# A change to a kernel

A Trainium2 kernel in raw Bass. Each change is traced through the code before it is run; then its result is given, and at the end why.

## The inputs

From the reference program:

~~~python
D_MODEL = 1024
BATCH = 1
SEQ = 128
DEPTH = 1
DEC_BATCH = 1
DEC_SEQ = 512
PAST_LEN = 128
GRID_W = 64
N_FOUR_GROUPS = 4
FOUR_GROUP = 128
FOUR_W = N_FOUR_GROUPS * FOUR_GROUP
N_HEADS = 4
HEAD_K = 128
HEAD_V = 128
HGRN_K_W = N_HEADS * HEAD_K
HGRN_V_W = N_HEADS * HEAD_V
D_FF = 2816
CHUNK = 32
N_MOD = 9
EPS = 1e-6
IN_COLS = FOUR_W + 3 * HGRN_K_W + 2 * HGRN_V_W + 2 * D_MODEL
kernel_name = "hybrid_fnet_hgrn2_macaron_diffusion_step"
_drawn_inputs = setup_inputs
def setup_inputs(seed: int = 0) -> dict:
    key = jax.random.key(seed)
    ks = jax.random.split(key, 17)
    n = jax.random.normal
    f32 = jnp.float32
    return {
        "x_prompt": n(ks[0], (BATCH, SEQ, D_MODEL), f32),
        "x_sample": n(ks[1], (DEC_BATCH, DEC_SEQ, D_MODEL), f32),
        "state_hgrn": 0.5 * n(ks[2], (DEC_BATCH, DEPTH, 2, N_HEADS, HEAD_K, HEAD_V), f32),
        "c": n(ks[3], (DEC_BATCH, D_MODEL), f32),
        "c_ctx": n(ks[4], (D_MODEL,), f32),
        "w_mod": 0.5 * D_MODEL ** -0.5 * n(ks[5], (DEPTH, D_MODEL, N_MOD * D_MODEL), f32),
        "b_mod": 0.01 * n(ks[6], (DEPTH, N_MOD * D_MODEL), f32),
        "norm_pre": 1.0 + 0.05 * n(ks[7], (DEPTH, 3, D_MODEL), f32),
        "norm_post": 1.0 + 0.05 * n(ks[8], (DEPTH, 3, D_MODEL), f32),
        "ffn_w_in": D_MODEL ** -0.5 * n(ks[9], (DEPTH, 2, D_MODEL, 2 * D_FF), f32),
        "ffn_w_out": D_FF ** -0.5 * n(ks[10], (DEPTH, 2, D_FF, D_MODEL), f32),
        "w_in": D_MODEL ** -0.5 * n(ks[11], (DEPTH, D_MODEL, IN_COLS), f32),
        "w_four": FOUR_W ** -0.5 * n(ks[12], (DEPTH, FOUR_W, D_MODEL), f32),
        "hgrn_gain": 1.0 + 0.05 * n(ks[13], (DEPTH, HGRN_V_W), f32),
        "w_hgrn": HGRN_V_W ** -0.5 * n(ks[14], (DEPTH, HGRN_V_W, D_MODEL), f32),
        "w_out": D_MODEL ** -0.5 * n(ks[15], (DEPTH, D_MODEL, D_MODEL), f32),
        "lb_logits": 0.5 * n(ks[16], (DEPTH + 1, 2, HGRN_K_W), f32),
    }
def setup_inputs(seed=0):
    import zlib
    import numpy as np
    out = dict(_drawn_inputs(seed))
    spreads = {}
    factors = {'state_hgrn': 8.0, 'norm_post': 3.451, 'hgrn_gain': 6.248}
    for name, (base, spread) in spreads.items():
        noise = np.random.default_rng([zlib.crc32(name.encode()), seed]).standard_normal(out[name].shape)
        drawn = base * np.exp(spread * noise) if base else spread * noise
        out[name] = __import__('jax').numpy.asarray(drawn.astype(out[name].dtype))
    for name, factor in factors.items():
        out[name] = (out[name] * factor).astype(out[name].dtype)
    return out
~~~

## The kernel

This version passes the check below. Parts that the changes do not touch are left out, as marked.

~~~python
import concourse.bass as bass
from concourse import mybir
P = 128
D = 1024
KT = D // P
CTX, LAT = 128, 512
T = CTX + LAT
HALF = T // 2
QT = T // 4
NCH = T // P
DFF = 2816
FT = DFF // P
# ... lines 13 to 20 left out
u8 = mybir.dt.uint8
ACT = mybir.ActivationFunctionType
# ... lines 23 to 45 stand in the diff
MOD_AFTER = [2, 3, 5]
EARLY_GATES = 3
# ... lines 48 to 59 left out
def plan():
    base, buf, free, order, need, fresh = {}, [], [], [], [], []
    held, landed = {}, {}
    for name, count, ring, again in STAGES:
        base[name] = len(buf)
# ... lines 65 to 83 left out
    base["end"] = len(buf)
    half = FT // 2
    for f in ("0", "1"):
        free[base[f"out{f}A"] + 3] = base[f"out{f}A"] - 1
        free[base[f"out{f}B"] + 1] = base[f"out{f}A"] + half + 5
        free[base[f"out{f}B"] + 2] = base[f"out{f}A"] + half + 9
    for n, k in ((0, 11), (2, 14), (4, 17), (6, 21), (7, 21)):
        free[base["vuA"] + n] = base["out0B"] + half + k // 2
# ... lines 92 to 102 stand in the diff
                       t_const, t_dft, t_mask, y_prompt, y_sample, new_state):
    BASE, BUF, FREE, ORDER, NEED, FRESH = plan()
# ... lines 105 to 108 left out
    def place(name, shape, dtype, at=None):
# ... lines 110 to 112 left out
        if at is None:
# ... lines 114 to 125 left out
    M32 = place("M32", [P, FT, T], fp32, at=mid_at)
    slab_at = [top[0] + 8192 * s for s in range(3)]
    top[0] += 3 * 8192
    TT = [place(f"TT{s}", [P, T], fp32) for s in (0, 1)]
# ... lines 130 to 148 left out
    def slab_buffer(name, at, row=P):
        step = KT * P * 4 if row == P else P * 4
        hi = place(f"{name}_hi", [P, KT, row], fp32r, at=at)
# ... lines 152 to 172 left out
    W = []
    for name, count, _, _ in STAGES:
# ... lines 175 to 220 left out
    T2, T1, T4 = combination("T2", FT), combination("T1", FT + 4), combination("T4", FT + 8)
    T3 = (Hhi[:, 0:KH, HALF:T], Hlo[:, 0:KH, HALF:T])
    T3_IN = [place(f"T3_in{f}", [P, KH, HALF], fp32, at=tile_at(n)) for f, n in enumerate((6, 14))]
    BSUM = [place(f"BSUM{f}", [P, KH, HALF], fp32, at=tile_at(n)) for f, n in enumerate((4, 20))]
    A_P1, A_U2 = TT[0][:, 0:HALF], TT[0][:, HALF:T]
    A_U3, A_C22 = TT[1][:, 0:HALF], TT[1][:, HALF:T]
    A_C12, A_C21 = TT[2][:, 0:HALF], TT[2][:, HALF:T]
# ... lines 228 to 246 left out
    def sem(name):
        if name not in sems:
            sems[name] = nc.alloc_semaphore(name)
        return sems[name]
    raw_full = [sem(f"raw_full{s}") for s in range(13)]
    hi_done, lo_done = sem("hi_done"), sem("lo_done")
    slab_done = sem("slab_done")
# ... lines 254 to 267 left out
    def y_need(b, t, blk):
        grp = int(t > 2)
        if t in (2, 4):
            return slab_done, BASE[out_stage(b, grp)] + (blk + 1) * out_slabs(b)
# ... lines 272 to 278 left out
    def level_ap(tensor, hd, first, tokens, h):
        base = tensor[:, 0, hd % 2, first:first + tokens]
        return bass.AP(base.tensor, base.offset,
# ... lines 282 to 291 stand in the diff
    S_AT = ring_entries()
    def seven_banks(f, p):
        if (f, p) == (0, 0):
            return [bank(n)[:, 0:HALF] for n in (4, 5, 0, 3)]
        sets = (((4, 2, 0, 3), (5, 2, 1, 3)), ((4, 5, 0, 1), (6, 7, 2, 3)))[f]
        return [bank(n)[:, 0:HALF] for n in sets[p % 2]]
# ... lines 298 to 307 left out
    def _(sp):
# ... lines 309 to 315 left out
        def load(i, k0, kn, src):
            if FREE[i] >= 0:
                sp.wait_ge(slab_done, FREE[i] + 1)
            sp.dma_start(W[i][2][:, k0:k0 + kn, :], src).then_inc(raw_full[BUF[i]], 16)
        def load_wide(i, w, k, first_col):
            if FREE[i] >= 0:
                sp.wait_ge(slab_done, FREE[i] + 1)
# ... lines 323 to 331 left out
        def load_pair(first, w, j):
            load(first, 0, KT, w[:, :, j * P:(j + 1) * P])
            load(first + 1, 0, KT, w[:, :, DFF + j * P:DFF + (j + 1) * P])
        def load_gains(b):
            sp.wait_ge(sem("g_out"), 16)
            sp.wait_ge(slab_done, BASE[OUT_A[b]] + (0 if b == 1 else 1))
# ... lines 338 to 365 left out
            load_mod(i)
# ... lines 367 to 378 stand in the diff
        wo0 = ffn_w_out[0, 0].rearrange("(k p) n -> p k n", p=P)
# ... lines 380 to 388 left out
        for hd in range(NH):
            for m, first_col in enumerate((W_IN_Q, W_IN_ZF, W_IN_ZB, W_IN_G)):
# ... lines 391 to 394 left out
        for m, (kind, n) in enumerate(MERGE):
# ... lines 396 to 402 left out
                load(i, 0, KT, wi[:, :, at:at + P])
# ... lines 404 to 413 stand in the diff
        for t in range(NCH - 1):
# ... lines 415 to 423 left out
    def _(pool):
        def subtract(i, k0, k1):
            hi, lo, full = W[i]
            return nc.gpsimd.tensor_tensor(lo[:, k0:k1, :], full[:, k0:k1, :], hi[:, k0:k1, :].bitcast(fp32),
                                           ALU.subtract)
        for i, half in FIRST_LO:
            pool.wait_ge(hi_done, i + 1)
            if half == 0 and i:
                pool.wait_ge(sem("h0_ready"), (1, KT // 2)[i - 1])
            subtract(i, 4 * half, 4 * half + 4).then_inc(sem("first_lo"), 1)
# ... lines 434 to 450 stand in the diff
            low(*(x[:, :, :] for x in s1)).then_inc(sem("seven_lo"), 1)
            pool.wait_ge(sem("seven_hi"), 7 * p + 5)
            low(*(x[:, 0:KH, :] for x in value)).then_inc(sem("seven_lo"), 1)
            pool.wait_ge(sem("seven_hi"), 7 * p + 6)
            low(*(x[:, KH:KT, :] for x in value)).then_inc(sem("seven_lo"), 1)
            pool.wait_ge(sem("seven_hi"), 7 * p + 7)
            low(*(x[:, :, :] for x in s4)).then_inc(sem("seven_lo"), 1)
        for n, i in enumerate(FRESH):
            if n < 3 or i in LO_DVE:
                continue
# ... lines 461 to 467 stand in the diff
                pool.wait_ge(sem("y_sum"), NCH)
            pool.wait_ge(hi_done, n + 1)
            for k in range(0, KT, step):
                m = subtract(i, k, k + step)
            m.then_inc(lo_done, 1)
    @block.tensor
    def _(pe):
        mm = nc.tensor.matmul
        def passes(i, hi, lo):
            return enumerate(((W[i][0], hi), (W[i][0], lo), (W[i][1], hi)))
        def slab_ready(i):
            n = ORDER[i]
            if FRESH[n] in LO_DVE:
                pe.wait_ge(sem("lo_dve"), LO_DVE.index(FRESH[n]) + 1)
            else:
                pe.wait_ge(lo_done, n + 1 - 3 - sum(1 for i in LO_DVE if i < FRESH[n]))
        def slab(i, outs, x, spans, k_of=range(KT), lead=True, tail=True):
            for n, k in enumerate(k_of):
                hi, lo = x[n]
# ... lines 487 to 495 left out
        def wide(i, hi, lo, k, tiles, bank_of, lead, tail, done=None, used_up=True):
# ... lines 497 to 507 left out
            if used_up:
                m.then_inc(slab_done, 1)
# ... lines 510 to 527 left out
        def mod_slab(w, i, first=False):
# ... lines 529 to 601 left out
        def mixer_out():
# ... lines 603 to 619 left out
            for t in GROUP[1]:
                for m in range(2 * n):
# ... lines 622 to 624 left out
                    if (t, m) in ((3, 3), (3, 7), (4, 5)):
# ... lines 626 to 632 stand in the diff
                    pe.wait_ge(sem("u3_done"), n)
                elif grp == 0:
                    pe.wait_ge(sem("hid_b"), n)
                    pe.wait_ge(sem("c21_done"), n)
                elif blk == 0:
                    pe.wait_ge(sem("hid_b"), n)
# ... lines 639 to 651 left out
        def product(out, w, x, add=False):
            for k in range(KH):
                for a, (wk, xk) in enumerate(((w[0], x[0]), (w[0], x[1]), (w[1], x[0]))):
                    m = mm(out, wk[:, k, :], xk[:, k, :], start=not add and k == 0 and a == 0,
                           stop=k == KH - 1 and a == 2, skip_group_check=add)
            return m
        def quadrant(x, k0, k1, c0=None, c1=None):
            if c0 is None:
# ... lines 660 to 662 left out
        b11, b21, b22 = quadrant(H, 0, KH, 0, HALF), quadrant(H, KH, KT, 0, HALF), quadrant(H, KH, KT, HALF, T)
        def seven_products(f, p):
            _, gate, value = seven_slabs(f, p)
# ... lines 666 to 695 stand in the diff
            pe.wait_ge(sem("seven_lo"), 5 * p + 3)
            pe.wait_ge(sem("u2_done"), p + 1)
            if first:
                pe.wait_ge(sem("t3_lo"), f + 1)
            product(y, quadrant(value, 0, KH), T3, True).then_inc(sem("product"), 1)
            pe.wait_ge(sem("seven_lo_dve"), 2 * p + 2)
            pe.wait_ge(sem("p1_copied"), p + 1)
            product(x, quadrant(gate, KH, KT), b21, True).then_inc(slab_done, 1)
            pe.wait_ge(sem("seven_lo"), 5 * p + 4)
            if first:
                pe.wait_ge(sem("t_lo"), 3 * f + 3)
            elif not (f and second):
                pe.wait_ge(sem("c21_done"), back)
            product(v, quadrant(value, KH, KT), T4).then_inc(slab_done, 1)
            pe.wait_ge(sem("seven_lo"), 5 * p + 5)
            pe.wait_ge(sem("c22_done"), p + 1)
            product(z, s4, b22, True).then_inc(sem("product"), 1)
        def first_slab(n, ks):
            pe.wait_ge(sem("first_lo"), FIRST_LO.index((n, ks[-1] // 4)) + 1)
            for k in ks:
                pe.wait_ge(sem("h0_ready"), k + 1)
                hi, lo = h_tiles[k]
# ... lines 718 to 721 left out
            if ks[-1] == KT - 1:
                m.then_inc(slab_done, 1)
# ... lines 724 to 731 left out
        def late_mods(n):
            if n in MOD_AFTER:
                late_mod(MOD_AFTER.index(n))
# ... lines 735 to 741 left out
        first_slab(2, (1, 2, 3))
# ... lines 743 to 749 stand in the diff
                slab(3, both(1), h_tiles, SPAN2).then_inc(slab_done, 1)
                late_mods(3)
            else:
                slab_ready(2 * j)
                pe.wait_ge(sem("gate_ready"), j)
                slab(2 * j, both(0), h_tiles, SPAN2).then_inc(slab_done, 1)
                late_mods(2 * j)
                slab_ready(2 * j + 1)
                pe.wait_ge(sem("hid_ready"), j)
# ... lines 759 to 765 stand in the diff
            if p == last_mod + 1:
# ... lines 767 to 773 left out
        for grp, stage in enumerate(("vuA", "vuB")):
            for m in range(8):
                blk, k = m // 4, 2 * (m % 4)
                if m == 0:
                    pe.wait_ge(sem("h_lo"), 3 if grp == 0 else NCH)
# ... lines 779 to 789 left out
        def quarter(i, pr, part):
# ... lines 791 to 794 left out
            if part == 3:
                m.then_inc(slab_done, 1)
# ... lines 797 to 808 left out
        def level(hd, lev):
            pe.wait_ge(sem("kx_ready"), 7 * hd + lev)
            pe.wait_ge(sem("q_done"), 8 * hd + lev)
            if lev == 1:
                if hd:
                    pe.wait_ge(sem("o_full"), hd)
                else:
                    pe.wait_ge(sem("h_lo"), NCH)
# ... lines 817 to 937 left out
        def branch(m, n):
# ... lines 939 to 950 left out
            slab(i, both(b), [(Ohi[k], Olo[k]) for k in range(NH)], SPAN2, range(NH, KT)).then_inc(slab_done, 1)
        for m, (kind, n) in enumerate(MERGE):
# ... lines 953 to 957 left out
            for part in range(4):
# ... lines 959 to 969 left out
                if m == 4 and part == 2:
# ... lines 971 to 977 stand in the diff
            for u in range(2):
                i = BASE["in1A"] + 2 * j + u
                slab_ready(i)
                if j == 1:
# ... lines 982 to 1000 stand in the diff
        last_slabs()
    @block.scalar
    def _(act):
        A = nc.scalar.activation
        prepared = [0]
        def next_hi():
# ... lines 1007 to 1009 left out
            A(W[i][0], W[i][2], ACT.Copy).then_inc(hi_done, 1)
        def after_slab(i, lag=1):
            act.wait_ge(slab_done, i + 1)
# ... lines 1013 to 1043 left out
        def mod_rows(slabs, rows):
            act.wait_ge(sem("mod_mm"), slabs)
            A(rows[:, :], PP[3][:, 0, :], ACT.Copy).then_inc(sem("modrow"), 1)
        def first_hi(k):
            act.wait_ge(sem("h0_32"), k + 1)
            A(Hhi[:, k, :], HL32[:, k, :], ACT.Copy).then_inc(sem("h0_hi"), 1)
# ... lines 1050 to 1081 left out
        def h_hi(b, t):
            act.wait_ge(sem("h_32"), b * NCH + t + 1)
            act.wait_ge(sem("h_32b"), b * NCH + t + 1)
            A(Hhi[:, :, tile_cols(t)], HL32[:, :, tile_cols(t)], ACT.Copy).then_inc(sem("h_hi"), 1)
# ... lines 1086 to 1092 left out
        def out_group(b, grp):
# ... lines 1094 to 1097 left out
            for m in range(2 * n if (b, grp) != (2, 1) else 2 * n - LAST):
                after_slab(i + m, 2 if grp else 1)
                if m == n - 1:
# ... lines 1101 to 1107 stand in the diff
                if grp == 1 and b == 2 and m in (0, 1, 2):
                    y_std(b, m)
            for t in GROUP[grp]:
                y_square(b, t, 1)
# ... lines 1112 to 1124 stand in the diff
                t, step = m // 6, m % 6
# ... lines 1126 to 1131 left out
                elif t < 3 and step == 5:
                    h_high_half(b, t)
                    h_hi(b, t)
        def mixer_boundary():
            i = BASE["woA"]
# ... lines 1137 to 1181 left out
        def gate_out(n, outs):
            if n:
                act.wait_ge(sem("hid_ready"), n)
            A(outs[0], outs[1], ACT.Silu).then_inc(sem("gate_ready"), 1)
        def late_rows(p):
# ... lines 1187 to 1189 left out
            if p == last_mod + 4:
                act.wait_ge(sem("g_T"), 1)
                A(GROW[:, :], PP[3][0:48, 1, 3 * P:4 * P], ACT.Copy).then_inc(sem("g_rows"), 1)
                act.wait_ge(sem("g_rows"), 1)
                act.dma_start(g_rows, GROW[:, :]).then_inc(sem("g_out"), 16)
        def gate_highs(f, p):
            i, gate, _ = seven_slabs(f, p)
            act.wait_ge(raw_full[BUF[i]], NEED[i])
            for k in (0, KH):
                A(gate[0][:, k:k + KH, :], gate[2][:, k:k + KH, :], ACT.Copy).then_inc(sem("seven_hi"), 1)
# ... lines 1200 to 1206 stand in the diff
            act.wait_ge(sem("s_made"), 4 * p + 3)
            A(value[0][:, 0:KH, :], value[2][:, 0:KH, :], ACT.Copy).then_inc(sem("seven_hi"), 1)
            act.wait_ge(raw_full[BUF[i + 1]], NEED[i + 1])
# ... lines 1210 to 1257 stand in the diff
            after_slab(2 * j + 1)
# ... lines 1259 to 1262 left out
        for grp, stage in enumerate(("vuA", "vuB")):
            for m in range(8):
# ... lines 1265 to 1267 left out
                if m % 4 == 3:
                    blk = m // 4
                    at = (0, 3)[blk] if grp == 0 else (0, 2)[blk] - 3
                    for t in GROUP[grp]:
                        A((VT, UT)[blk][:, t, :], bank(at + t), ACT.Copy).then_inc(sem("vu_out"), 1)
        heads = BASE["heads"]
        def evac_slab(h, m):
            i = heads + 4 * h + m
            act.wait_ge(slab_done, i + 1)
# ... lines 1277 to 1284 left out
        def level_keys(hd, lev):
# ... lines 1286 to 1293 left out
            A(KX[lev % 2][:, :].rearrange("p (b e c) -> p b e c", e=2, c=h), level_ap(KD, hd, 0, T, h),
              ACT.Copy).then_inc(sem("kx_ready"), 1)
# ... lines 1296 to 1312 left out
        def context_states(hd):
# ... lines 1314 to 1317 left out
            A(SO[:, :, :], PP[pr][:, :, 0:P], ACT.Copy).then_inc(sem("so_ready"), 1)
# ... lines 1319 to 1330 left out
        def positions_re(g):
# ... lines 1332 to 1334 left out
            A(VRI[:, 0, :], PP[1][:, 0, 0:NF], ACT.Copy).then_inc(sem("v_re"), 1)
        def channels_im(g):
            act.wait_ge(sem("yf_ready"), g + 1)
            A(VRI[:, 0, :], PP[1][:, 1, 0:NF], ACT.Copy).then_inc(sem("im_moved"), 1)
        load_states(0)
        for h in range(NH):
# ... lines 1341 to 1358 left out
            A(ATN[:, :, :], near(pair_of(h, 0)), ACT.Copy).then_inc(sem("at_start"), 1)
# ... lines 1360 to 1362 left out
        def gate_sigmoid(m, n, pr):
            act.wait_ge(slab_done, merge + m + 1)
# ... lines 1365 to 1373 left out
        def y_high(g):
            act.wait_ge(sem("y_four"), g + 1)
            A(Yhi[g][:, :], YF[:, g, :], ACT.Copy).then_inc(sem("y_hi"), 1)
        def o_high(hd):
            act.wait_ge(sem("o_full"), hd + 1)
            A(Ohi[hd][:, :], GT[:, hd, :], ACT.Copy).then_inc(sem("o_hi"), 1)
        def merged_hi(n):
            act.wait_ge(sem("mg_ready"), n + 1)
            A(MGhi[:, n, :], TT[2][:, :], ACT.Copy).then_inc(sem("mg_hi"), 1)
# ... lines 1383 to 1400 left out
        for m, (kind, n) in enumerate(MERGE):
# ... lines 1402 to 1407 left out
                gate_sigmoid(m, n, int(kind == "gb"))
# ... lines 1409 to 1426 stand in the diff
    @block.vector
    def _(dve):
        V = nc.vector
        chain = [0]
        def link(ins):
            chain[0] += 1
            ins.then_inc(sem("dve_chain"), 1)
            dve.wait_ge(sem("dve_chain"), chain[0])
        V.memset(S2[:, :, :], 0.0).then_inc(sem("s2_zero"), 1)
        V.memset(ones_d[:, :], 1.0 / D).then_inc(sem("ones_set"), 1)
        link(V.memset(SEL[:, :, :], 0.0))
# ... lines 1438 to 1446 left out
        V.tensor_tensor(LB[:, 2, :], VB[:, 12:20], LB[:, 0, :], ALU.subtract).then_inc(sem("lb_max"), 1)
# ... lines 1448 to 1482 left out
        for r in range(2):
# ... lines 1484 to 1488 left out
            for k in ks:
# ... lines 1490 to 1492 left out
                V.tensor_tensor(Hlo[:, k, :], HL32[:, k, :], Hhi[:, k, :].bitcast(fp32), ALU.subtract)\
                    .then_inc(sem("h0_ready"), 1)
# ... lines 1495 to 1499 left out
        def y_gain(b, t, blk):
            dve.wait_ge(sem("g_in"), 32 * (b + 1))
            dve.wait_ge(sem("y_ss"), y_seq(b, t, blk) + 1)
            V.tensor_tensor(YB[:, 4 * blk:4 * blk + 4, tile_cols(t)], quads(bank(y_bank(b, t, blk))),
                            gains_of(t)[:, 4 * blk:4 * blk + 4, :], ALU.mult).then_inc(sem("y_g"), 1)
# ... lines 1505 to 1508 left out
        def x_add(b, t):
# ... lines 1510 to 1512 left out
            V.scalar_tensor_tensor(quads(XTOK[:, t, :]), YB[:, :, tile_cols(t)], ST[:, 4, t:t + 1],
                                   quads(XTOK[:, t, :]), ALU.mult, ALU.add).then_inc(sem("x_new"), 1)
        def x_add_last():
# ... lines 1516 to 1518 left out
            for half in range(2):
                ks, cols = slice(4 * half, 4 * half + 4), slice(half * WIDE, half * WIDE + WIDE)
                V.scalar_tensor_tensor(quads(XTOK[:, 4, cols]), YB[:, ks, tile_cols(4)], ST[:, 4, 4:5],
                                       quads(XTOK[:, 4, cols]), ALU.mult, ALU.add).then_inc(sem("x_last"), 1)
# ... lines 1523 to 1533 left out
        def h_low(b, t):
            dve.wait_ge(sem("h_hi"), b * NCH + t + 1)
            V.tensor_tensor(Hlo[:, :, tile_cols(t)], HL32[:, :, tile_cols(t)], Hhi[:, :, tile_cols(t)].bitcast(fp32),
                            ALU.subtract).then_inc(sem("h_lo"), 1)
        def slab_low(stage, m):
            i = BASE[stage] + m
            assert i in LO_DVE
            hi, lo, full = W[i]
            dve.wait_ge(hi_done, ORDER[i] + 1)
            V.tensor_tensor(lo, full, hi.bitcast(fp32), ALU.subtract).then_inc(sem("lo_dve"), 1)
# ... lines 1544 to 1595 left out
        def whole(k0, c0, out):
# ... lines 1597 to 1607 stand in the diff
            V.tensor_tensor(T1[2][:, :, :], t3[:, :, :], bsum[:, :, :], ALU.subtract).then_inc(sem("t_made"), 1)
            dve.wait_ge(sem("t_made"), 4 * f + 1)
            link(whole(KH, HALF, bsum))
            V.tensor_tensor(T2[2][:, :, :], bsum[:, :, :], T1[2][:, :, :], ALU.subtract).then_inc(sem("t_made"), 1)
            V.tensor_tensor(t3[:, :, :], bsum[:, :, :], t3[:, :, :], ALU.subtract).then_inc(sem("t_made"), 1)
# ... lines 1613 to 1623 stand in the diff
            V.tensor_tensor(s1[2][:, :, :], a21, a22, ALU.add).then_inc(sem("s_made"), 1)
            if third:
                dve.wait_ge(sem("product"), 5 * (p - 2) + 5)
            dve.wait_ge(sem("s_made"), 4 * p + 1)
            V.tensor_tensor(s2[2][:, :, :], s1[2][:, :, :], a11, ALU.subtract).then_inc(sem("s_made"), 1)
            V.tensor_tensor(a21, a11, a21, ALU.subtract).then_inc(sem("s_made"), 1)
# ... lines 1630 to 1636 stand in the diff
            V.tensor_tensor(s4[2][:, :, :], gate[2][:, KH:KT, :], s2[2][:, :, :], ALU.subtract)\
                .then_inc(sem("s_made"), 1)
# ... lines 1639 to 1645 stand in the diff
                .then_inc(sem("seven_lo_dve"), 1)
# ... lines 1647 to 1663 stand in the diff
                .then_inc(sem("mid_split"), 1)
# ... lines 1665 to 1670 left out
            V.memset(LB[:, 0, 0:1], 0.0).then_inc(sem("mod_set"), 2)
# ... lines 1672 to 1681 stand in the diff
                dve.wait_ge(sem("product"), 5 * n + 2)
                if n:
                    dve.wait_ge(sem("c12_done"), n)
# ... lines 1685 to 1691 stand in the diff
                    whole_low(f, 0)
                dve.wait_ge(sem("product"), 5 * n + 4)
# ... lines 1694 to 1696 left out
                dve.wait_ge(sem("u3_done"), n + 1)
# ... lines 1698 to 1724 stand in the diff
            if j == 0:
                token_combinations(0)
            if j == 1:
                first_sums(0, 0)
                last_sum(0, 0)
                lows(0, 0)
# ... lines 1731 to 1743 left out
        def mix_tiles():
# ... lines 1745 to 1750 left out
            V.tensor_tensor(UT[:, 2, :], UM[:, 0, :], UM[:, 1, :], ALU.subtract).then_inc(sem("u_mixed"), 1)
# ... lines 1752 to 1757 left out
        def gated(h, m, dst):
# ... lines 1759 to 1761 left out
            V.tensor_tensor(two(dst), two(TT[0][:, :]), halves(0), ALU.mult).then_inc(sem("tt0_free"), 1)
# ... lines 1763 to 1777 left out
        def scale_queries(hd, lev):
# ... lines 1779 to 1793 left out
            V.tensor_tensor(tot[:, :, :, 0], tot[:, :, :, 0], tot[:, :, :, h], ALU.mult).then_inc(sem("f_done"), 1)
# ... lines 1795 to 1914 left out
        for m, (kind, n) in enumerate(MERGE):
# ... lines 1916 to 1918 left out
            dve.wait_ge(slab_done, BASE["merge"] + m + 1)
# ... lines 1920 to 1949 left out
                h_low(1, t - 1)
# ... lines 1951 to 1972 stand in the diff
_INS = ["x_prompt", "x_sample", "state_hgrn", "c", "c_ctx", "w_mod", "b_mod", "norm_pre", "norm_post", "ffn_w_in",
# ... lines 1974 to 2006 left out
~~~

## The check

Each version is built for the chip and then run in the instruction-level simulator with its race detector on. The run must end, and the outputs must be finite and agree with the reference within bounds. A version can fail by a data race, a semaphore race, a deadlock, NaN or inf, wrong values, a read of memory that it has not written, or a refusal by the build. The simulator fills memory that was never written with NaN and refuses most reads of bytes that still belong to an earlier tile.

## Change 1, to the kernel above

~~~diff
--- before.py
+++ after.py
@@ -23,23 +23,26 @@
 ALU = mybir.AluOpType
 GROUP = ((0, 1, 2), (3, 4))
 G_COLS = ((0, 384), (384, 640))
-EARLY_PAIRS = 3
-SEVEN = FT - EARLY_PAIRS
+EARLY = (3, 2)
+SEVEN = tuple(FT - e for e in EARLY)
+SEVEN_AT = (0, SEVEN[0])
+SEVEN_END = (SEVEN[0], SEVEN[0] + SEVEN[1])
+HIDDEN = (EARLY[0], EARLY[0] + EARLY[1], EARLY[0] + 2 * EARLY[1])
 KH = KT // 2
 SEVENTHS = ("in0s", "in1s")
 KEEP = [6, 7, 8, 9, 10]
 STAGES = [
-    ("in0", 2 * EARLY_PAIRS, [0, 1, 2, 11, 0, 1], False),
-    ("in0s", 2 * SEVEN, [12, 2, 0, 1], False),
+    ("in0", 2 * EARLY[0], [0, 1, 2, 11, 0, 1], False),
+    ("in0s", 2 * SEVEN[0], [12, 2, 0, 1], False),
     ("out0A", FT, [0, 1, 2, 3], False), ("out0B", FT, [2, 4, 5, 0, 1], False),
     ("vuA", 8, [6, 0, 7, 1, 8, 2, 9, 10], False), ("vuB", 8, [6, 0, 7, 1, 8, 2, 9, 10], True),
     ("heads", 4 * NH, [0, 1, 2], False),
     ("merge", 3 * KT, [1, 2, 0], False),
     ("woA", KT, KEEP[:3] + [1, 2, 0] + KEEP[3:], False),
     ("woB", KT, KEEP[:3] + [1, 2, 0] + KEEP[3:], True),
-    ("in1A", 2 * EARLY_PAIRS, KEEP[:2] + [1, 2, 0] + KEEP[2:3], False),
-    ("in1B", 2 * EARLY_PAIRS, KEEP[:2] + [1, 2, 0] + KEEP[2:3], True),
-    ("in1s", 2 * SEVEN, [12, 9] + [1, 2, 0, 12] * SEVEN, False),
+    ("in1A", 2 * EARLY[1], KEEP[:2] + [1, 2], False),
+    ("in1B", 2 * EARLY[1], KEEP[:2] + [1, 2], True),
+    ("in1s", 2 * SEVEN[1], [12, 9, 0, 8] + [1, 2, 12, 0] * SEVEN[1], False),
     ("out1A", FT, [1, 2, 0, 3], False), ("out1B", FT, [0, 4, 5, 1, 2], False),
 ]
 MOD_ROUNDS = ((0, 2), (1, 3))
@@ -92,11 +95,12 @@
     branch = base["merge"] + MERGE.index(("br", 3))
     for n, after in ((0, branch), (1, branch), (2, branch), (6, base["woA"] - 1), (7, base["woA"] - 1)):
         free[base["woA"] + n] = after
-    for n, after in ((0, base["woA"]), (1, base["woA"] + 1)) + ((5, base["in1A"] - 1),):
+    for n, after in ((0, base["woA"]), (1, base["woA"] + 1)):
         free[base["in1A"] + n] = after
     free[base["in0s"]] = 3
     free[base["in1s"]] = base["in1A"] - 1
     free[base["in1s"] + 1] = base["in1A"] - 1
+    free[base["in1s"] + 3] = base["in1A"] - 1
     return base, buf, free, order, need, fresh
 def hybrid_step_kernel(nc, x_prompt, x_sample, state_hgrn, c, c_ctx, w_mod, b_mod, norm_pre, norm_post,
                        ffn_w_in, ffn_w_out, w_in, w_four, hgrn_gain, w_hgrn, w_out, lb_logits,
@@ -282,10 +286,12 @@
                        [[4 * T, P], [2 * h, tokens // (2 * h)], [2 * T + h, 2], [1, h]])
     def early_bank(grp, j, u):
         return ((4, 0), (6, 2))[grp][j % 2] + u
+    def first_tokens(f):
+        return (T1, T2) if f else (T2, T1)
     def ring_entries():
         s1, s2, s4, spare_one = 0, 1, 2, 3
         entries = []
-        for _ in range(SEVEN):
+        for _ in range(max(SEVEN)):
             entries.append((RING[s1], RING[s2], RING[s4]))
             s1, s2, s4, spare_one = s2, spare_one, s1, s4
         return entries
@@ -367,12 +373,12 @@
         for n in (4, 5):
             load_in0(n)
         next_mod(2)
-        j = EARLY_PAIRS
+        j = EARLY[0]
         load(BASE["in0s"] + 1, 0, KT, w0[:, :, DFF + j * P:DFF + (j + 1) * P])
         sp.wait_ge(sem("mod_mm"), MOD_EARLY + 2)
         load(BASE["in0s"], 0, KT, w0[:, :, j * P:(j + 1) * P])
-        for p in range(1, SEVEN):
-            j = EARLY_PAIRS + p
+        for p in range(1, SEVEN[0]):
+            j = EARLY[0] + p
             load_pair(BASE["in0s"] + 2 * p, w0, j)
             if 2 + p < MOD_LATE:
                 next_mod(2 + p)
@@ -404,10 +410,10 @@
         wo = w_out[0].rearrange("(k p) n -> p k n", p=P)
         load_out(1, 0, wo)
         w1 = ffn_w_in[0, 1].rearrange("(k p) n -> p k n", p=P)
-        for j in range(EARLY_PAIRS):
+        for j in range(EARLY[1]):
             load_pair(BASE["in1A"] + 2 * j, w1, j)
-        for j in range(EARLY_PAIRS, FT):
-            load_pair(BASE["in1s"] + 2 * (j - EARLY_PAIRS), w1, j)
+        for j in range(EARLY[1], FT):
+            load_pair(BASE["in1s"] + 2 * (j - EARLY[1]), w1, j)
         wo1 = ffn_w_out[0, 1].rearrange("(k p) n -> p k n", p=P)
         load_out(2, 0, wo1)
         load_out(2, 1, wo1)
@@ -434,17 +440,18 @@
         def low(hi, lo, full):
             return nc.gpsimd.tensor_tensor(lo, full, hi.bitcast(fp32), ALU.subtract)
         def token_lows(f):
-            for n, x in enumerate((T2, T1)):
+            for n, x in enumerate(first_tokens(f)):
+                pool.wait_ge(sem("t_made"), 4 * f + (2, 3)[n])
                 pool.wait_ge(sem("t_hi"), 3 * f + n + 1)
                 low(*(y[:, :, :] for y in x)).then_inc(sem("t_lo"), 1)
         def seven_low(f, p):
             _, gate, value = seven_slabs(f, p)
             s1, _, s4 = S_AT[p]
-            p += f * SEVEN
+            p += SEVEN_AT[f]
             pool.wait_ge(sem("s_made"), 4 * p + 3)
             pool.wait_ge(sem("seven_hi"), 7 * p + 1)
             low(*(x[:, 0:KH, :] for x in gate)).then_inc(sem("seven_lo"), 1)
-            if p == f * SEVEN:
+            if p == SEVEN_AT[f]:
                 pool.wait_ge(sem("t_hi"), 3 * f + 3)
                 low(*(y[:, :, :] for y in T4)).then_inc(sem("t_lo"), 1)
             pool.wait_ge(sem("seven_hi"), 7 * p + 4)
@@ -461,7 +468,7 @@
             if i in (BASE["out0A"], BASE["out1A"]):
                 token_lows(int(i == BASE["out1A"]))
             if i in (BASE["out0A"], BASE["out1A"]):
-                for p in range(SEVEN):
+                for p in range(SEVEN[int(i == BASE["out1A"])]):
                     seven_low(int(i == BASE["out1A"]), p)
             step = 2 if BASE["heads"] <= i < BASE["merge"] + 2 * EARLY_GATES else 4
             if i == BASE["vuA"] + 2:
@@ -626,7 +633,7 @@
                         to_features(1, {(3, 3): 1, (3, 7): 2, (4, 5): 3}[t, m])
         def out_banks_free(b, grp, blk):
             if b != 1:
-                n = (b // 2 + 1) * SEVEN
+                n = SEVEN_END[b // 2]
                 if grp == 0 and blk == 0:
                     pe.wait_ge(sem("g_rows"), 1)
                     pe.wait_ge(sem("hid_a"), n)
@@ -666,30 +673,32 @@
             s1, s2, s4 = S_AT[p]
             x, y, z, v = seven_banks(f, p)
             first, second = p == 0, p == 1
-            p += f * SEVEN
+            p += SEVEN_AT[f]
             back = p - f
             pe.wait_ge(sem("seven_lo"), 5 * p + 1)
             if second and f:
-                pe.wait_ge(sem("hid_ready"), 3 * EARLY_PAIRS)
+                pe.wait_ge(sem("hid_ready"), HIDDEN[2])
             elif second:
                 pe.wait_ge(sem("u3_done"), 1)
             elif not first and not second:
                 pe.wait_ge(sem("hid_a"), p - 1)
+            if first and f:
+                pe.wait_ge(sem("gate_ready"), HIDDEN[1])
             product(x, quadrant(gate, 0, KH), b11).then_inc(sem("product"), 1)
             pe.wait_ge(sem("seven_lo_dve"), 2 * p + 1)
             if first:
-                pe.wait_ge(sem("t_lo"), 3 * f + 1)
+                pe.wait_ge(sem("t_lo"), 3 * f + first_tokens(f).index(T2) + 1)
                 if f:
-                    pe.wait_ge(sem("hid_ready"), 2 * EARLY_PAIRS)
+                    pe.wait_ge(sem("hid_ready"), HIDDEN[1])
             elif second and not f:
-                pe.wait_ge(sem("hid_ready"), EARLY_PAIRS)
+                pe.wait_ge(sem("hid_ready"), EARLY[0])
             elif not second:
                 pe.wait_ge(sem("u3_done"), back)
             product(y, s2, T2).then_inc(sem("product"), 1)
             pe.wait_ge(sem("seven_lo"), 5 * p + 2)
             if first:
                 pe.wait_ge(sem("t_lo"), 3 * f + 2)
-                pe.wait_ge(sem("hid_ready"), (1 + f) * EARLY_PAIRS)
+                pe.wait_ge(sem("hid_ready"), HIDDEN[f])
             elif not second:
                 pe.wait_ge(sem("hid_b"), p - 1)
             product(z, s1, T1).then_inc(sem("product"), 1)
@@ -743,7 +752,7 @@
         for n in range(3):
             first_slab(n, range(KT // 2, KT))
         late_mods(2)
-        for j in range(1, EARLY_PAIRS):
+        for j in range(1, EARLY[0]):
             if j == 1:
                 slab_ready(3)
                 pe.wait_ge(sem("hid_ready"), 1)
@@ -759,7 +768,7 @@
                 slab(2 * j + 1, both(1), h_tiles, SPAN2).then_inc(slab_done, 1)
                 late_mods(2 * j + 1)
         last_mod = MOD_LATE - len(MOD_AFTER) - 1
-        for p in range(SEVEN):
+        for p in range(SEVEN[0]):
             seven_products(0, p)
             if p <= last_mod:
                 late_mod(len(MOD_AFTER) + p)
@@ -971,7 +980,7 @@
                     output_spread(last)
         mixer_out()
         pe.wait_ge(sem("h_lo"), NCH + 3)
-        for j in range(EARLY_PAIRS):
+        for j in range(EARLY[1]):
             if j == 0:
                 for done in ("y_ss", "y_g"):
                     pe.wait_ge(sem(done), y_seq(1, 2, 1) + 1)
@@ -982,19 +991,19 @@
                     for done in ("y_ss", "y_g"):
                         pe.wait_ge(sem(done), y_seq(1, 4, 1) + 1)
                 elif j > 1:
-                    pe.wait_ge(sem("hid_ready" if u else "gate_ready"), EARLY_PAIRS + j - 1)
+                    pe.wait_ge(sem("hid_ready" if u else "gate_ready"), HIDDEN[0] + j - 1)
                 slab(i, (bank(early_bank(0, j, u)),), h_tiles, (G_COLS[0],)).then_inc(slab_done, 1)
                 if (j, u) == (0, 1):
                     to_features(1, 4)
         pe.wait_ge(sem("h_lo"), 2 * NCH)
-        for j in range(EARLY_PAIRS):
+        for j in range(EARLY[1]):
             for u in range(2):
                 i = BASE["in1B"] + 2 * j + u
                 slab_ready(i)
                 if j > 1:
-                    pe.wait_ge(sem("hid_ready" if u else "gate_ready"), 2 * EARLY_PAIRS + j - 1)
+                    pe.wait_ge(sem("hid_ready" if u else "gate_ready"), HIDDEN[1] + j - 1)
                 slab(i, (bank(early_bank(1, j, u)),), h_tiles, (G_COLS[1],)).then_inc(slab_done, 1)
-        for p in range(SEVEN):
+        for p in range(SEVEN[1]):
             seven_products(1, p)
         out_group(2, 0, Mlo, Mhi, ("mid_split", FT))
         out_group(2, 1, Mlo, Mhi, None)
@@ -1101,7 +1110,8 @@
                     for t in GROUP[grp]:
                         y_square(b, t, 0)
                 if b != 1 and grp == 0:
-                    for j in range(EARLY_PAIRS + 2 * m + 3, min(FT, EARLY_PAIRS + 2 * m + 5)):
+                    e = EARLY[b // 2]
+                    for j in range(e + 2 * m + 3, min(FT, e + 2 * m + 5)):
                         whole_high(b // 2, j)
                 if grp == 1 and b < 2:
                     first_steps(b, m)
@@ -1112,13 +1122,13 @@
                 if (b, grp) == (2, 1):
                     y_std(b, t)
         def whole_high(f, j):
-            if j < EARLY_PAIRS:
-                act.wait_ge(sem("hid_ready"), (1 + 2 * f) * EARLY_PAIRS)
-                act.wait_ge(sem("product"), 5 * (f + 1) * SEVEN - 3)
+            if j < EARLY[f]:
+                act.wait_ge(sem("hid_ready"), HIDDEN[2 * f])
+                act.wait_ge(sem("product"), 5 * SEVEN_END[f] - 3)
             else:
-                act.wait_ge(sem("product"), 5 * (f + 1) * SEVEN)
-                act.wait_ge(sem("hid_a"), f * SEVEN + j - EARLY_PAIRS + 1)
-                act.wait_ge(sem("hid_b"), f * SEVEN + j - EARLY_PAIRS + 1)
+                act.wait_ge(sem("product"), 5 * SEVEN_END[f])
+                act.wait_ge(sem("hid_a"), SEVEN_AT[f] + j - EARLY[f] + 1)
+                act.wait_ge(sem("hid_b"), SEVEN_AT[f] + j - EARLY[f] + 1)
             A(Mlo[:, j, :], M32[:, j, :], ACT.Copy).then_inc(sem("whole_hi"), 1)
         def first_steps(b, m):
             if b == 0:
@@ -1200,7 +1210,7 @@
         def value_highs(f, p):
             i, _, value = seven_slabs(f, p)
             s1, s2, s4 = S_AT[p]
-            p += f * SEVEN
+            p += SEVEN_AT[f]
             act.wait_ge(sem("s_made"), 4 * p + 2)
             A(s2[0][:, :, :], s2[2][:, :, :], ACT.Copy).then_inc(sem("seven_hi"), 1)
             A(s1[0][:, :, :], s1[2][:, :, :], ACT.Copy).then_inc(sem("seven_hi"), 1)
@@ -1210,48 +1220,48 @@
             A(value[0][:, KH:KT, :], value[2][:, KH:KT, :], ACT.Copy).then_inc(sem("seven_hi"), 1)
             act.wait_ge(sem("s_made"), 4 * p + 4)
             A(s4[0][:, :, :], s4[2][:, :, :], ACT.Copy).then_inc(sem("seven_hi"), 1)
-        def token_highs(f):
-            act.wait_ge(sem("t_made"), 4 * f + 4)
-            for hi, _, whole in (T2, T1, T4):
-                A(hi[:, :, :], whole[:, :, :], ACT.Copy).then_inc(sem("t_hi"), 1)
+        def token_high(f, x):
+            act.wait_ge(sem("t_made"), 4 * f + (4 if f == 0 else 1 if x is T1 else 2 if x is T2 else 3))
+            A(x[0][:, :, :], x[2][:, :, :], ACT.Copy).then_inc(sem("t_hi"), 1)
         def second_gate(f, p):
-            act.wait_ge(sem("c12_done"), f * SEVEN + p + 1)
+            act.wait_ge(sem("c12_done"), SEVEN_AT[f] + p + 1)
             A(seven_banks(f, p)[2], A_C12, ACT.Silu).then_inc(sem("gate_b"), 1)
         def seven_gates(f):
             act.wait_ge(slab_done, BASE[SEVENTHS[f]])
             A(T3[0], T3_IN[f][:, :, :], ACT.Copy).then_inc(sem("t3_hi"), 1)
-            for p in range(SEVEN):
+            for p in range(SEVEN[f]):
                 i, _, _ = seven_slabs(f, p)
                 x = seven_banks(f, p)[0]
-                n = f * SEVEN + p
+                n = SEVEN_AT[f] + p
                 if p:
                     second_gate(f, p - 1)
                     act.wait_ge(sem("u3_done"), n)
                 else:
-                    act.wait_ge(sem("hid_ready"), (1 + 2 * f) * EARLY_PAIRS)
+                    act.wait_ge(sem("hid_ready"), HIDDEN[2 * f])
                 act.wait_ge(sem("product"), 5 * n + 1)
                 A(A_P1, x, ACT.Copy).then_inc(sem("p1_copied"), 1)
-                if p + 1 < SEVEN:
+                if p + 1 < SEVEN[f]:
                     gate_highs(f, p + 1)
                     value_highs(f, p + 1)
                 else:
-                    for j in range(EARLY_PAIRS):
+                    for j in range(EARLY[f]):
                         whole_high(f, j)
                 if f == 0:
                     late_rows(p)
                 act.wait_ge(slab_done, i + 1)
                 A(x, x, ACT.Silu).then_inc(sem("gate_a"), 1)
-                if p + 2 >= SEVEN:
+                if p + 2 >= SEVEN[f]:
                     after_slab(i)
                     after_slab(i + 1)
-            second_gate(f, SEVEN - 1)
-            for j in range(EARLY_PAIRS, EARLY_PAIRS + 3):
+            second_gate(f, SEVEN[f] - 1)
+            for j in range(EARLY[f], EARLY[f] + 3):
                 whole_high(f, j)
-        for j in range(EARLY_PAIRS):
+        for j in range(EARLY[0]):
             after_slab(2 * j)
             gate_out(j, (two(TT[0][:, :]), halves(2 if j == 1 else 0)))
             if j == 1:
-                token_highs(0)
+                for x in (T2, T1, T4):
+                    token_high(0, x)
             if j == 2:
                 gate_highs(0, 0)
                 value_highs(0, 0)
@@ -1409,18 +1419,20 @@
         mixer_boundary()
         for stage, grp in (("in1A", 0), ("in1B", 1)):
             c0, c1 = G_COLS[grp]
-            for j in range(EARLY_PAIRS):
-                n = (1 + grp) * EARLY_PAIRS + j
+            for j in range(EARLY[1]):
+                n = HIDDEN[grp] + j
                 after_slab(BASE[stage] + 2 * j)
                 gate_out(n, (TT[0][:, c0:c1], bank(early_bank(grp, j, 0))[:, 0:c1 - c0]))
                 if (grp, j) == (0, 0):
                     h_high_half(1, 4)
                     h_hi(1, 4)
+                if (grp, j) == (0, 1):
+                    token_high(1, T1)
+                    gate_highs(1, 0)
                 if (grp, j) == (1, 0):
-                    token_highs(1)
-                if (grp, j) == (1, 1):
-                    gate_highs(1, 0)
+                    token_high(1, T2)
                     value_highs(1, 0)
+                    token_high(1, T4)
         seven_gates(1)
         out_group(2, 0)
         out_group(2, 1)
@@ -1597,11 +1609,7 @@
             ks, cs = slice(k0, k0 + KH), slice(c0, c0 + HALF)
             return V.tensor_tensor(out[:, :, :], Hhi[:, ks, cs].bitcast(fp32), Hlo[:, ks, cs].bitcast(fp32), ALU.add)
         def token_combinations(f):
-            if f:
-                dve.wait_ge(sem("h_lo"), 2 * NCH)
-                dve.wait_ge(sem("h_hi"), 2 * NCH)
-            else:
-                dve.wait_ge(sem("h0_ready"), KT)
+            dve.wait_ge(sem("h0_ready"), KT)
             t3, bsum = T3_IN[f], BSUM[f]
             whole(0, 0, bsum)
             link(whole(0, HALF, t3))
@@ -1613,11 +1621,32 @@
             dve.wait_ge(sem("t_made"), 4 * f + 3)
             link(whole(KH, 0, bsum))
             V.tensor_tensor(T4[2][:, :, :], T2[2][:, :, :], bsum[:, :, :], ALU.subtract).then_inc(sem("t_made"), 1)
+        def second_tokens_first_half():
+            dve.wait_ge(slab_done, BASE["in1A"])
+            dve.wait_ge(sem("h_lo"), NCH + 3)
+            dve.wait_ge(sem("h_hi"), NCH + 3)
+            whole(0, 0, T1[2])
+            link(whole(KH, 0, T4[2]))
+        def second_tokens_t1_t2_t4():
+            t3, bsum = T3_IN[1], BSUM[1]
+            dve.wait_ge(sem("h_lo"), 2 * NCH)
+            dve.wait_ge(sem("h_hi"), 2 * NCH)
+            link(whole(0, HALF, t3))
+            V.tensor_tensor(T1[2][:, :, :], t3[:, :, :], T1[2][:, :, :], ALU.subtract).then_inc(sem("t_made"), 1)
+            whole(KH, HALF, bsum).then_inc(sem("b22_whole"), 1)
+            dve.wait_ge(sem("t_made"), 5)
+            dve.wait_ge(sem("b22_whole"), 1)
+            V.tensor_tensor(T2[2][:, :, :], bsum[:, :, :], T1[2][:, :, :], ALU.subtract).then_inc(sem("t_made"), 1)
+            dve.wait_ge(sem("t_made"), 6)
+            V.tensor_tensor(T4[2][:, :, :], T2[2][:, :, :], T4[2][:, :, :], ALU.subtract).then_inc(sem("t_made"), 1)
+        def second_tokens_t3():
+            t3, bsum = T3_IN[1], BSUM[1]
+            V.tensor_tensor(t3[:, :, :], bsum[:, :, :], t3[:, :, :], ALU.subtract).then_inc(sem("t_made"), 1)
         def first_sums(f, p):
             i, gate, value = seven_slabs(f, p)
             s1, s2, _ = S_AT[p]
             third = p > 1
-            p += f * SEVEN
+            p += SEVEN_AT[f]
             dve.wait_ge(raw_full[BUF[i]], NEED[i])
             dve.wait_ge(raw_full[BUF[i + 1]], NEED[i + 1])
             a11, a21, a22 = gate[2][:, 0:KH, :], value[2][:, 0:KH, :], value[2][:, KH:KT, :]
@@ -1630,7 +1659,7 @@
         def last_sum(f, p):
             i, gate, _ = seven_slabs(f, p)
             _, s2, s4 = S_AT[p]
-            p += f * SEVEN
+            p += SEVEN_AT[f]
             if p:
                 dve.wait_ge(sem("product"), 5 * (p - 1) + 3)
             dve.wait_ge(sem("s_made"), 4 * p + 2)
@@ -1639,7 +1668,7 @@
         def lows(f, p):
             _, gate, _ = seven_slabs(f, p)
             s2 = S_AT[p][1]
-            p += f * SEVEN
+            p += SEVEN_AT[f]
             dve.wait_ge(sem("s_made"), 4 * p + 4)
             dve.wait_ge(sem("seven_hi"), 7 * p + 3)
             V.tensor_tensor(s2[1][:, :, :], s2[2][:, :, :], s2[0][:, :, :].bitcast(fp32), ALU.subtract)\
@@ -1647,17 +1676,17 @@
             hi, lo, full = (y[:, KH:KT, :] for y in gate)
             V.tensor_tensor(lo, full, hi.bitcast(fp32), ALU.subtract).then_inc(sem("seven_lo_dve"), 1)
         def c12(f, p):
-            z, n = seven_banks(f, p)[2], f * SEVEN + p
+            z, n = seven_banks(f, p)[2], SEVEN_AT[f] + p
             dve.wait_ge(sem("product"), 5 * n + 5)
             dve.wait_ge(sem("u2_done"), n + 1)
             if n:
                 dve.wait_ge(sem("gate_b"), n)
             V.tensor_tensor(A_C12, A_U2, z, ALU.add).then_inc(sem("c12_done"), 1)
         def hidden_b(f, p):
-            z, n = seven_banks(f, p)[2], f * SEVEN + p
+            z, n = seven_banks(f, p)[2], SEVEN_AT[f] + p
             dve.wait_ge(sem("gate_b"), n + 1)
             dve.wait_ge(sem("c22_done"), n + 1)
-            V.tensor_tensor(M32[:, EARLY_PAIRS + p, HALF:T], z, A_C22, ALU.mult).then_inc(sem("hid_b"), 1)
+            V.tensor_tensor(M32[:, EARLY[f] + p, HALF:T], z, A_C22, ALU.mult).then_inc(sem("hid_b"), 1)
         def whole_low(f, j):
             dve.wait_ge(sem("whole_hi"), f * FT + j + 1)
             V.tensor_tensor(Mhi[:, j, :], M32[:, j, :], Mlo[:, j, :].bitcast(fp32), ALU.subtract)\
@@ -1672,10 +1701,10 @@
         def seven_sums(f):
             dve.wait_ge(sem("t3_hi"), f + 1)
             V.tensor_tensor(T3[1], T3_IN[f][:, :, :], T3[0].bitcast(fp32), ALU.subtract).then_inc(sem("t3_lo"), 1)
-            for p in range(SEVEN):
+            for p in range(SEVEN[f]):
                 i, _, _ = seven_slabs(f, p)
                 x, y, z, v = seven_banks(f, p)
-                n = f * SEVEN + p
+                n = SEVEN_AT[f] + p
                 if p:
                     c12(f, p - 1)
                 dve.wait_ge(sem("p1_copied"), n + 1)
@@ -1685,7 +1714,7 @@
                 V.tensor_tensor(A_U2, A_P1, y, ALU.add).then_inc(sem("u2_done"), 1)
                 if p:
                     hidden_b(f, p - 1)
-                if p + 1 < SEVEN:
+                if p + 1 < SEVEN[f]:
                     first_sums(f, p + 1)
                     last_sum(f, p + 1)
                 else:
@@ -1698,27 +1727,25 @@
                 if n:
                     dve.wait_ge(sem("hid_b"), n)
                 V.tensor_tensor(A_C22, A_U3, z, ALU.add).then_inc(sem("c22_done"), 1)
-                if p + 1 < SEVEN:
+                if p + 1 < SEVEN[f]:
                     lows(f, p + 1)
                 else:
-                    whole_low(f, 1)
-                    whole_low(f, 2)
+                    for j in range(1, EARLY[f]):
+                        whole_low(f, j)
                 dve.wait_ge(slab_done, i + 2)
                 if n:
                     dve.wait_ge(sem("hid_a"), n)
                 V.tensor_tensor(A_C21, A_U3, v, ALU.subtract).then_inc(sem("c21_done"), 1)
                 dve.wait_ge(sem("gate_a"), n + 1)
                 dve.wait_ge(sem("c21_done"), n + 1)
-                V.tensor_tensor(M32[:, EARLY_PAIRS + p, 0:HALF], x, A_C21, ALU.mult).then_inc(sem("hid_a"), 1)
+                V.tensor_tensor(M32[:, EARLY[f] + p, 0:HALF], x, A_C21, ALU.mult).then_inc(sem("hid_a"), 1)
                 if f == 0 and p == MOD_LATE - len(MOD_AFTER) + 1:
                     late_vectors()
-            for j in range(3, EARLY_PAIRS):
+            c12(f, SEVEN[f] - 1)
+            hidden_b(f, SEVEN[f] - 1)
+            for j in range(EARLY[f], FT):
                 whole_low(f, j)
-            c12(f, SEVEN - 1)
-            hidden_b(f, SEVEN - 1)
-            for j in range(EARLY_PAIRS, FT):
-                whole_low(f, j)
-        for j in range(EARLY_PAIRS):
+        for j in range(EARLY[0]):
             dve.wait_ge(slab_done, 2 * j + 2)
             dve.wait_ge(sem("gate_ready"), j + 1)
             V.tensor_tensor(two(M32[:, j, :]), two(TT[0][:, :]), halves(1), ALU.mult).then_inc(sem("hid_ready"), 1)
@@ -1951,22 +1978,22 @@
         def early_hidden(grp, j):
             c0, c1 = G_COLS[grp]
             dve.wait_ge(slab_done, BASE[("in1A", "in1B")[grp]] + 2 * j + 2)
-            n = (1 + grp) * EARLY_PAIRS + j
+            n = HIDDEN[grp] + j
             dve.wait_ge(sem("gate_ready"), n + 1)
             V.tensor_tensor(M32[:, j, c0:c1], TT[0][:, c0:c1], bank(early_bank(grp, j, 1))[:, 0:c1 - c0], ALU.mult)\
                 .then_inc(sem("hid_ready"), 1)
+        second_tokens_first_half()
         early_hidden(0, 0)
         h_affine(1, 4)
         h_low(1, 4)
         early_hidden(0, 1)
-        token_combinations(1)
-        early_hidden(0, 2)
+        second_tokens_t1_t2_t4()
         early_hidden(1, 0)
         first_sums(1, 0)
         last_sum(1, 0)
+        second_tokens_t3()
+        lows(1, 0)
         early_hidden(1, 1)
-        lows(1, 0)
-        early_hidden(1, 2)
         seven_sums(1)
         first_group(2)
     block_cm.__exit__(None, None, None)
~~~

### Trace

1. The hunks, in order.
- Constants: `EARLY = (3, 2)` gives SEVEN = (19, 20), SEVEN_AT = (0, 19), SEVEN_END = (19, 39), HIDDEN = (3, 5, 7). The in1A/in1B rings become bufs 6, 7, 1, 2. The in1s ring becomes 12, 9, 0, 8, then 1, 2, 12, 0 repeated.
- plan(): the FREE entry for in1A+5 goes and one for in1s+3 comes.
- `first_tokens`, `ring_entries`: token order for f=1, and 20 ring entries.
- Loads: loop bounds.
- Pool: `token_lows` gains a `t_made` wait; indices by SEVEN_AT.
- PE: thresholds on `hid_ready`, `gate_ready`, `t_lo`; loop bounds.
- ACT: `whole_high` thresholds; `token_highs(f)` becomes `token_high(f, x)` with lower `t_made` counts; `gate_highs(1, 0)` moves earlier; T1, T2 and T4 highs are spread out.
- DVE: `token_combinations(1)` becomes three functions, with the T3 part after `last_sum(1, 0)`; the `whole_low` loops and `early_hidden` list change.

2. Counts. `hid_ready` and `gate_ready` gain 3 in the first feed-forward, 2 in in1A and 2 in in1B, reaching 3, 5 and 7, which is HIDDEN. `product` rises five per p, so f=1 ends at 5*39 = 195; `whole_high` waits for 195, or 192 for early tiles. `whole_hi` is made FT times per f: j = 0..1, then 2..4 in `seven_gates(1)`, then from 5 in `out_group` (e+2m+3 = 5 at m=0). The DVE order 1, then 2..21 agrees, given j=0 in the left-out branch lines. Counts close.

3. Does the in1s ring overwrite a live slab? p=0 uses 12, 9; p=1 uses 0, 8; p=2 uses 1, 2; p=3 uses 12, 0; the last, p=19, uses 12, 0. Buf 8 was last a wo slab, and `free[base["in1s"] + 3] = base["in1A"] - 1` makes its load wait for every wo slab. Bufs 1 and 2 at p=2 follow in1B+2 and in1B+3; buf 12 at p=3 follows in1s+0. The default FREE computation is left out, but the old ring had the same kind of reuse. Whether buf 8 shares bytes with RING[3] rests on left-out lines.

4. PE waits for f=1. `product(x, ...)` at p=0 gets `gate_ready >= 5`, and y and z get `hid_ready >= 5`, freeing the in1A banks 4, 5, 0 and 1. Its x bank is 4 and y bank 5, z bank 0, v bank 1. At p=1 the bank of x is 6 and `hid_ready >= 7` covers in1B's last reader. T2 is second in `first_tokens(1)`, so `t_lo >= 3+2`; the z product also waits for 5, which covers T1 at 4. These close.

5. Deadlock between ACT and DVE around in1? ACT at (0,1): `gate_out(4)` needs `hid_ready >= 4` from `early_hidden(0, 0)`; `token_high(1, T1)` needs `t_made >= 5`, made after `early_hidden(0, 1)`, which needs only `gate_ready >= 5`, already given. At (1,0): `gate_out(5)` needs `hid_ready` 5; T2 needs `t_made` 6, made before `early_hidden(1, 0)`; `value_highs(1, 0)` needs `s_made` up to 4*19+4 = 80, made after it; T4 needs 7. DVE `lows(1, 0)` needs `seven_hi >= 7*19+3`, given by two gate highs and the s2 high. No cycle.

6. Token arithmetic. T1[2] receives b11 and T4[2] receives b21, linked. t3 = b12 is linked, T1 = b12 - b11, T2 = b22 - T1 after `t_made` 5 and `b22_whole`, T4 = T2 - b21 after `t_made` 6. The values match the old function. The first half reads columns 0..319, within tiles 0..2, covered by `h_lo >= NCH + 3`.

7. T3 remains. DVE: `V.tensor_tensor(t3[:, :, :], bsum[:, :, :], t3[:, :, :], ALU.subtract).then_inc(sem("t_made"), 1)`, in place in T3_IN[1], raising `t_made` from 7 to 8. Its reader is ACT in `seven_gates(1)`: `act.wait_ge(slab_done, BASE[SEVENTHS[f]])`, then `A(T3[0], T3_IN[f][:, :, :], ACT.Copy)`. Which wait orders the copy behind the subtraction? Before the change `token_highs(1)` waited for `t_made >= 8` on ACT. Now `4 * f + (4 if f == 0 else 1 if x is T1 else 2 if x is T2 else 3)` asks for 5, 6 and 7. Nothing printed on ACT waits for 8.

8. Could another wait stand in? The subtraction follows `last_sum(1, 0)` and precedes `lows(1, 0)` and `early_hidden(1, 1)` on DVE.
- `value_highs(1, 0)` waits for `s_made` 80, which `last_sum` posts, the instruction just before the subtraction.
- At (1,1), `gate_out(6)` waits for `hid_ready >= 6`, posted by `early_hidden(1, 0)`, before it.
- `slab_done >= BASE["in1s"]` counts PE slabs through in1B+3. In the in1B loop the wait on ACT or DVE work is under `if j > 1:`, never true for j in 0, 1. Slab readiness and `h_lo >= 2 * NCH` come earlier than T3.
- `hid_ready >= HIDDEN[2]` = 7 would follow the subtraction, but stands after the T3 copy, in the p=0 branch.
- The left-out part of `after_slab` prepares slab highs from `raw_full`; no printed line there names `t_made`.
So on printed lines the copy is unordered with the DVE write.

9. Does engine independence make this real? The Trainium skill's overview says that engines run their own streams in parallel and are ordered only through semaphores. DVE's subtraction covers 4*320 = 1280 fp32 per partition; meanwhile ACT finishes three or four highs and the gate. It may well end first in time, giving right values, but no semaphore edge says so. The later DVE `t3_lo` operation waits for `t3_hi`, too late for this pair. The suspicion stands: SBUF write on DVE against read on ACT over T3_IN[1].

10. For f=0, `token_high(0, x)` waits for 4 each time, so T3_IN[0] stays covered. The fault is particular to f=1.

11. Weighing. Counts, banks and queue order close. The possible aliases of buf 8 and of the early T1 and T4 wholes depend on left-out placements. The unordered pair on T3_IN[1] is present on every schedule, since the only wait with threshold 8 was removed. A race detector is forecast to report it before values are compared.

Verdict before the run: it fails with a data race (chance of passing: 8 in 100).

### Result

The version failed with a data race.

~~~text
RaceCondition: Single-core race (core 0)
READ(T3_in1_222) without proper synchronization with prior op WRITE(T3_in1_222) which is DVE instruction #806, but this READ is only synchronized with DVE instructions through #805.
Prior Instruction I-15361 : DVE TensorTensor out=[dt.float32@T3_in1_222_set:[[1280, 128], [1, 1280]]] in=[dt.float32@BSUM1_224_set:[[1280, 128], [1, 1280]], dt.float32@T3_in1_222_set:[[1280, 128], [1, 1280]]] op=AluOpType.subtract  update:S[t_made]++1
Current Instruction I-12944 : ACT Activation wait:S[slab_done]>=168 out=[dt.float32r@Hhi_50_set+320:[[5120, 128], [640, 4], [1, 320]]] in=[dt.float32@T3_in1_222_set:[[1280, 128], [1, 1280]], 0, 1, 0] func=ActivationFunctionType.Copy  update:S[t3_hi]++1
~~~

## Trying a fix

Steps 7 and 8 found this. DVE #806 is the subtraction into `T3_in1`, the eighth `t_made`. The ACT copy waits only for `slab_done` 168 and is ordered through DVE #805. The wait for 8, lost with `token_highs`, belongs before that copy.

~~~diff
--- before.py
+++ after.py
@@ -1229,4 +1229,5 @@
         def seven_gates(f):
             act.wait_ge(slab_done, BASE[SEVENTHS[f]])
+            act.wait_ge(sem("t_made"), 4 * f + 4)
             A(T3[0], T3_IN[f][:, :, :], ACT.Copy).then_inc(sem("t3_hi"), 1)
             for p in range(SEVEN[f]):
~~~

The wait asks for 4 when f is 0 and 8 when f is 1, exactly the totals DVE posts, so both copies follow their subtraction. No cycle appears: before the eighth post DVE needs `gate_ready` 6 and raw slabs, which ACT and the loads give earlier. What remains is a second fault later in the 20 products, likely only in placements such as buf 8, which rest on left-out lines. Chance of passing: 80 in 100.

The patched version passed the check.

The pass confirms that the wait for the eighth `t_made` orders the T3 copy behind the subtraction and that the check finds no second fault; the patched version was not run on a chip. It cures the fault. It gives up only the unordered overlap of the subtraction with the copy and with the ACT instructions queued behind it. Raising T4's threshold in `token_high` from 7 to 8 would also order the copy, but would hold T4's high back too. The forecast's doubt over buf 8 guessed at left-out placements.

## Why change 1 failed

The deciding rule is in the Trainium skill's overview: engines run in parallel, only semaphores order them, and unsynced access to one memory is a real hazard. Before the change, `token_highs(1)` put its `t_made` wait earlier on the same ACT queue, so every later ACT instruction, the T3 copy included, was covered. A chip could copy b12, the unsubtracted value, into T3; whether timing would show it was not run.

The trace in hindsight. Steps 7 and 8 decided it, by listing the ACT waits that remain and ruling out the substitutes.

Step 5 is false where it says `early_hidden(0, 1)` "needs only `gate_ready >= 5`": it also waits for `slab_done` at `BASE["in1A"]` + 4, which PE posts without needing T1, so no cycle follows. Step 2 is false where it puts j=0 in left-out lines: `whole_low(f, 0)` is printed, under the `else:` in `seven_sums`, and the order still agrees.

Step 9's "three or four highs" was a timing guess; the printed ACT highs behind `s_made` 80 are two, s4 and T4. The aliases of buf 8 and RING[3] in step 3 rested on left-out placements; the patched version's pass settles that doubt for the simulator.

To carry over. When one wait that covered several products is split into a wait per product, find for each product, including those read elsewhere, which remaining wait on the reading engine reaches its increment, directly or through another engine's waits.
